# A change to a kernel

A Trainium2 kernel in raw Bass. Each change is traced through the code before it is run; then its result is given, and at the end why.

## The inputs

From the reference program:

~~~python
D_MODEL = 1024
BATCH = 1
SEQ = 256
DEPTH = 2
DEC_BATCH = 8
DEC_SEQ = 8
PAST_LEN = 256
PAGE_SIZE = 128
N_RET_LAYERS = DEPTH // 2
N_MOBA_LAYERS = DEPTH - N_RET_LAYERS
RET_HEADS = 4
RET_DK = D_MODEL // RET_HEADS
RET_DV = 2 * RET_DK
RET_VW = RET_HEADS * RET_DV
RET_CHUNK = 128
ROPE_BASE = 10000.0
MOBA_HEADS = 8
MOBA_HD = D_MODEL // MOBA_HEADS
MOBA_W = MOBA_HEADS * MOBA_HD
MOBA_BLOCK = 256
MOBA_TOPK = 3
MOBA_Q_BLOCK = 64
REL_BUCKETS = 32
REL_MAX_DIST = 128
EPS = 1e-6
kernel_name = "yoco_retention_moba_step"
_drawn_inputs = setup_inputs
def setup_inputs(seed: int = 0) -> dict:
    key = jax.random.key(seed)
    ks = jax.random.split(key, 20)
    n_pages = PAST_LEN // PAGE_SIZE
    n_used = DEC_BATCH * n_pages
    n_phys = n_used + n_used // 4
    def nrm(k, shape, scale):
        return jax.random.normal(k, shape, jnp.float32) * scale
    def gain(k, shape):
        return 1.0 + 0.02 * jax.random.normal(k, shape, jnp.float32)
    ret_in_w = 2 * RET_HEADS * RET_DK + 2 * RET_VW
    return {
        "x_prompt": nrm(ks[0], (BATCH, SEQ, D_MODEL), 1.0),
        "x_sample": nrm(ks[1], (DEC_BATCH, DEC_SEQ, D_MODEL), 1.0),
        "state_ret": nrm(ks[2], (N_RET_LAYERS, DEC_BATCH, RET_HEADS, RET_DK, RET_DV), RET_DK ** -0.5),
        "cache_k": nrm(ks[3], (n_phys, PAGE_SIZE, MOBA_HEADS, MOBA_HD), 1.0),
        "cache_v": nrm(ks[4], (n_phys, PAGE_SIZE, MOBA_HEADS, MOBA_HD), 1.0),
        "page_table": jax.random.permutation(ks[5], n_phys)[:n_used].reshape(DEC_BATCH, n_pages).astype(jnp.int32),
        "ret_norm_w": gain(ks[6], (N_RET_LAYERS, D_MODEL)),
        "ret_w_in": nrm(ks[7], (N_RET_LAYERS, D_MODEL, ret_in_w), D_MODEL ** -0.5),
        "ret_gn_w": gain(ks[8], (N_RET_LAYERS, RET_HEADS, RET_DV)),
        "ret_w_out": nrm(ks[9], (N_RET_LAYERS, RET_VW, D_MODEL), RET_VW ** -0.5),
        "kv_norm_w": gain(ks[10], (D_MODEL,)),
        "w_kv": nrm(ks[11], (D_MODEL, 2 * MOBA_W), D_MODEL ** -0.5),
        "k_norm_w": gain(ks[12], (MOBA_HD,)),
        "moba_norm_w": gain(ks[13], (N_MOBA_LAYERS, D_MODEL)),
        "moba_w_in": nrm(ks[14], (N_MOBA_LAYERS, D_MODEL, 2 * MOBA_W), D_MODEL ** -0.5),
        "q_norm_w": gain(ks[15], (N_MOBA_LAYERS, MOBA_HD)),
        "moba_w_out": nrm(ks[16], (N_MOBA_LAYERS, MOBA_W, D_MODEL), MOBA_W ** -0.5),
        "rel_bias": nrm(ks[17], (REL_BUCKETS, MOBA_HEADS), 0.5),
    }
def setup_inputs(seed=0):
    import zlib
    import numpy as np
    out = dict(_drawn_inputs(seed))
    spreads = {}
    factors = {'ret_gn_w': 5.472,
     'kv_norm_w': 2.907,
     'k_norm_w': 3.073,
     'moba_norm_w': 8.0,
     'q_norm_w': 8.0}
    for name, (base, spread) in spreads.items():
        noise = np.random.default_rng([zlib.crc32(name.encode()), seed]).standard_normal(out[name].shape)
        drawn = base * np.exp(spread * noise) if base else spread * noise
        out[name] = __import__('jax').numpy.asarray(drawn.astype(out[name].dtype))
    for name, factor in factors.items():
        out[name] = (out[name] * factor).astype(out[name].dtype)
    return out
~~~

## The kernel

This version passes the check below. Parts that the changes do not touch are left out, as marked.

~~~python
import math
from contextlib import ExitStack
import numpy as np
import concourse.bass as bass
from concourse import mybir
F32 = mybir.dt.float32
F32R = mybir.dt.float32r
I32 = mybir.dt.int32
ALU = mybir.AluOpType
ACT = mybir.ActivationFunctionType
AX = mybir.AxisListType
P = 128
D = 1024
KT = D // P
TP, TS = 256, 64
T = TP + TS
NSEQ, NEW = 8, 8
RH, DK, DV = 4, 256, 512
MH, HD = 8, 128
PAST, PAGE = 256, 128
NPG = PAST // PAGE
# ... lines 22 to 25 left out
RAW = 3
NST = 8
NCP = 4
FAR = PAST + NEW - 1
LINE = 392
TOK = [(0, P), (P, P), (TP, TS)]
# ... lines 32 to 38 left out
C_KDP = C_QD + RH * TS
# ... lines 40 to 43 left out
def shape_constants():
    half = DK // 2
# ... lines 46 to 49 left out
    scale = DK ** -0.5
# ... lines 51 to 56 left out
    same = (t[:, None] // NEW == t[None, :] // NEW) & (t[None, :] >= t[:, None])
    gap = np.maximum(t[None, :] - t[:, None], 0)
    c[:TS, C_DS:C_QD] = (np.where(same, 1, 0)[:, None, :] * np.exp(lg[None, :, None] * gap[:, None, :]) * scale).reshape(TS, -1)
    c[:, C_QD:C_KDP] = np.exp((t % NEW + 1)[None, :] * lg[:, None]).reshape(1, -1)
    for tile in range(2):
# ... lines 62 to 68 stand in the diff
    n = np.maximum(dist, 1).astype(np.float32)
    big = exact + (np.log(n / np.float32(exact)) / np.float32(math.log(MAX_DIST / exact))
                   * np.float32(BUCKETS - exact)).astype(np.int32)
# ... lines 72 to 79 stand in the diff
    return (3, 3, 3, 4, 3, 4)[n]
def tile_order(kind, a, b):
    return (2, 0, 1) if (kind, a, b) == ("mo", 1, 1) else tuple(range(TILES[kind]))
def make_schedule():
    chunks, steps, use, used = [], [], {}, [0] * 8
    def fill(bank, *key):
        use[(*key, bank)] = used[bank]
        used[bank] += 1
    tiles, tile_bank = [0], {}
    def chunk(kind, a, b, gaps):
# ... lines 90 to 97 left out
        for i in tile_order(kind, a, b):
            if i in starts:
                steps.append(("WS", c + 1, starts[i]))
            if whole == c and paired:
                at = tile_bank[c, i]
            else:
                at = tile_bank[whole, i] = tiles[0] % 3
# ... lines 105 to 120 left out
    banks = {"RP": (3,), "KT": (3, 4), "SC": (5,), "OP": (6, 7), "SF": (3, 4), "FX": (5,), "XC": (), "UP": (6, 7, 3, 4), "NA": (), "SS": (5,), "SR": (), "SG": (), "SM": (),
             "GNA": (), "US": (), "SH": (), "BT": (6,), "NORM": (7,), "QS": (), "QSS": (7,), "QR": (), "KP": (), "KS": (),
             "KX": (6, 7), "SN": (4,), "MB": (), "SE": (), "SA": (), "SD": (), "SB": (), "PV": (), "YC": (), "YT": (5,), "PG": (), "YA": (), "YB": (),
             "A": (3,), "B": (4,), "C": (6,), "W": (), "SQ": (), "NS": (), "RMS": (), "MP": (), "ME": (), "NB": (),
             "ST": (), "PN": (), "QT": (7,), "XR": ()}
    def add(*s):
        for b in banks[s[0]]:
# ... lines 128 to 138 stand in the diff
            fill(xr_bank(s[1]), *s)
        if s == ("PV", 0):
            fill(7, "OSM")
# ... lines 142 to 164 left out
    for at, step in ((0, ("XC", 3, 0)), (0, ("XC", 3, 1)), (1, ("SH", 2)), (4, ("FX", 3)), (4, ("GNA", 3)), (5, ("SG", 3)),
                     (6, ("SS", 3)), (8, ("SR", 3)), (9, ("SM", 3)), (11, ("SH", 3)), (13, ("UP", 3, 0)), (16, ("UP", 3, 1)),
                     (19, ("UP", 3, 2)), (22, ("UP", 3, 3)), (24, ("US", 3))):
# ... lines 168 to 185 left out
    g = [(mid[n], end[n]) for n in range(MH)]
    for c in range(4):
        chunk("mq", c, 0, g[2 * c:2 * c + 2])
    g = [[] for _ in range(30)]
# ... lines 190 to 205 stand in the diff
    g[29] += [("SD", 0), ("SD", 1)]
    g = halves(g)
# ... lines 208 to 211 left out
    for n, at in enumerate((6, 6, 9, 9, 12, 12, 15, 15, 21, 21, 24, 24, 27, 27, 30, 30)):
# ... lines 213 to 220 left out
        for lag, kind in ((4, "A"), (7, "B"), (9, "C")):
# ... lines 222 to 225 left out
    for n, at in enumerate((27, 28, 30, 30, 31, 31)):
# ... lines 227 to 237 left out
def build(nc, a):
# ... lines 239 to 241 left out
    with ctx:
        def sb(name, shape, dt=F32, stack=ctx):
            return stack.enter_context(nc.sbuf_tensor(name, shape, dt))
        def sem(name):
            return ctx.enter_context(nc.semaphore(name))
# ... lines 247 to 255 left out
        scr = sb("scr", [P, KT, T], F32, shared)
# ... lines 257 to 264 left out
        ident, own = eye[:, 0:P], eye[:, P:P + 4]
        wcols = sb("wcols", [P, 48])
# ... lines 267 to 270 left out
        W_RET, W_KV, W_MOBA, W_GN, W_Q = 0, 8, 16, 24, 40
# ... lines 272 to 327 left out
        cache = mb("cache", [P, NCP, D])
        mkT = mb("mkT", [P, MH, T])
        mqT = mb("mqT", [P, MH, T])
        mvp = mb("mvp", [P, 2, D])
        mvs = mb("mvs", [P, D])
        rows = mb("rows", [P, 3, 512])
        ktc = mb("ktc", [P, 2, MH, P])
        tb = mb("tb", [P, MH, TP])
        bs = mb("bs", [P, 2, PAST + NEW])
        bn = mb("bn", [P, 4, TS])
# ... lines 338 to 350 stand in the diff
        key_sq = scr.ap().rearrange("p k t -> p (k t)")[:, 0:512]
        th = rows.ap().rearrange("p t e -> p (t e)").rearrange("p (s x) -> p s x", s=2)[:, :, 0:T]
# ... lines 353 to 355 left out
        rsq, nmxs, dens = small[:, 0:20], small[:, 20:24], small[:, 24:28]
# ... lines 357 to 359 left out
        bank = [ctx.enter_context(nc.psum_tensor(f"bank{i}", [P, 512], F32)) for i in range(8)]
# ... lines 361 to 363 left out
        scratch = nc.dram_tensor("bias_lines", (P, MH, LINE), F32, kind="Internal").ap()
# ... lines 365 to 371 left out
        bank_read = [sem(f"bank_read{i}") for i in range(8)]
# ... lines 373 to 395 left out
        act_steps, dve_steps, pool_steps = sem("act_steps"), sem("dve_steps"), sem("pool_steps")
        table_loaded, knw_loaded, pages_loaded = sem("table_loaded"), sem("knw_loaded"), sem("pages_loaded")
# ... lines 398 to 403 stand in the diff
        pv_done = sem("pv_done")
        key_sq_done, key_sum_done, kss_done = sem("key_sq_done"), sem("key_sum_done"), sem("kss_done")
        rows_stored, pair_half = sem("rows_stored"), sem("pair_half")
        sa_max, sa_exp, sa_done = sem("sa_max"), sem("sa_exp"), sem("sa_done")
# ... lines 408 to 410 left out
        q_done, gate_done, tanh_done = sem("q_done"), sem("gate_done"), sem("tanh_done")
        yf_done, yfs_done = sem("yf_done"), sem("yfs_done")
        stored = sem("stored")
        class Steps:
            def __init__(self, eng, s):
                self.eng, self.s, self.n = eng, s, 0
            def __call__(self, ins):
                ins.then_inc(self.s, 1)
                self.n += 1
            def wait(self):
                self.eng.wait_ge(self.s, self.n)
        def await_free(pe, b, *key):
            if use[(*key, b)]:
                pe.wait_ge(bank_read[b], use[(*key, b)])
        def await_full(eng, b, *key):
            eng.wait_ge(bank_full[b], use[(*key, b)] + 1)
        def await_read(eng, b, *key):
            eng.wait_ge(bank_read[b], use[(*key, b)] + 1)
        def await_lo(eng, c, n):
            if c == 0 and n == 3:
# ... lines 431 to 446 stand in the diff
        lo_parts = [s for s in steps if s[0] in ("YB", "PG")]
        def y_hi(*step):
# ... lines 449 to 451 left out
        def await_ret_over(eng):
            for s in range(RH * NSEQ - NST, RH * NSEQ):
                eng.wait_ge(st_stored[s % NST], 16 * (s // NST + 1))
            eng.wait_ge(fin_stored, 16 * RH)
            eng.wait_ge(y_lo_done, RH)
# ... lines 457 to 477 left out
        def chunk_source(c):
            kind, h, i = chunks[c]
            if kind in PAIRED:
                src, off = {"rv": (a["ret_w_in"][0], 2 * RH * DK), "mk": (a["w_kv"], 0), "mv": (a["w_kv"], D),
# ... lines 482 to 489 left out
            src, off = {"mq": (a["moba_w_in"][0], 0), "mg": (a["moba_w_in"][0], D)}[kind]
# ... lines 491 to 504 left out
        def _(sp):
            n_stored = [0]
            skew = MH * LINE - 1
# ... lines 508 to 510 left out
            def load_chunk(c):
# ... lines 512 to 516 left out
                to, src = chunk_view(w_raw, c, c % RAW), chunk_source(c)
                sp.dma_start(to, src).then_inc(w_loaded[c % RAW], 16)
            def load_state(s):
# ... lines 520 to 523 left out
                elif s < 3:
                    await_full(sp, KT - 1, "X", KT - 1)
# ... lines 526 to 533 left out
            def load_pair(pair):
                load_state(2 * pair)
                load_state(2 * pair + 1)
            def store_pair(pair):
# ... lines 538 to 552 stand in the diff
            sp.dma_start(st[:, 1, 0:D // 2], x_rows[1][:, 0:D // 2]).then_inc(x_loaded[1], 16)
            sp.dma_start(st[0:TS, 2, 0:D // 2], x_rows[2][:, 0:D // 2]).then_inc(x_loaded[2], 16)
            sp.dma_start(to[:, 2:4], src[:, 2:4]).then_inc(first_w_loaded, 16)
            sp.dma_start(st[:, 1, D // 2:D], x_rows[1][:, D // 2:D]).then_inc(x_rest[0], 16)
            sp.dma_start(st[0:TS, 2, D // 2:D], x_rows[2][:, D // 2:D]).then_inc(x_rest[1], 16)
            sp.dma_start(to[:, 0:2], src[:, 0:2]).then_inc(second_w_loaded, 16)
            sp.dma_start(to[:, 4:8], src[:, 4:8]).then_inc(w_loaded[0], 16)
# ... lines 560 to 566 left out
            for step in steps:
                kind = step[0]
                if kind == "CHUNK":
# ... lines 570 to 577 left out
                    if 6 <= c < 10:
                        if c == 6:
                            sp.wait_ge(line_stored, 16)
                        r0 = P // 4 * (c - 6)
# ... lines 582 to 621 left out
                elif kind == "UP":
                    pair = 4 * step[1] + step[2]
# ... lines 624 to 635 left out
                elif kind == "ME" and 1 <= step[1] <= NCP:
                    if step[1] == 1:
                        sp.wait_ge(pages_loaded, 16)
                        await_ret_over(sp)
                        sp.dma_start(knw[:, :], bass.AP(a["k_norm_w"].tensor, 0, [[0, P], [1, HD]])).then_inc(knw_loaded, 16)
                    load_page(step[1] - 1)
# ... lines 642 to 651 stand in the diff
                        load_page(n + 3)
                    if n == 10:
                        await_full(sp, 5, "QSS")
                        sp.dma_start(tb[:, :, :], bass.AP(scratch.tensor, FAR - P, [[skew, P], [LINE, MH], [1, TP]]))\
                            .then_inc(tb_loaded, 16)
                elif kind == "KX" and step[1] % 2 == 0:
                    p = step[1] // 2
                    for t, (c0, m) in enumerate(TOK):
                        await_read(sp, *tile_use("mk", 3 * p + t))
                        sp.dma_start(k_out[t][:, 512 * p:512 * p + 512], rows[0:m, t, :]).then_inc(rows_stored, 16)
# ... lines 662 to 680 left out
        def _(pe):
            def close(mm, b):
                mm.then_inc(bank_full[b], 1)
# ... lines 684 to 759 left out
            for step in steps:
# ... lines 761 to 861 left out
                elif kind == "UP":
                    h, pair = step[1:]
# ... lines 864 to 868 left out
                    for q in range(4):
                        rows_at = slice(32 * q, 32 * q + 32)
# ... lines 871 to 885 left out
                elif kind == "QS":
                    g = step[1]
                    pe.wait_ge(q_sq_done, 4 * g + 4)
                    if g == 0:
                        pe.wait_ge(wide_cleared, 1)
                        await_free(pe, 5, "QSS")
# ... lines 892 to 894 left out
                    if g:
# ... lines 896 to 898 left out
                        close(mm, 5)
                elif kind == "QT":
                    await_read(pe, 5, "QSS")
                    await_free(pe, 7, *step)
# ... lines 903 to 944 stand in the diff
                        key_columns(i, 1)
                    for i in range(2):
                        close(key_columns(i, 2), 6 + i)
                elif kind == "SN":
# ... lines 949 to 959 stand in the diff
                    pe.wait_ge(sa_done, pair + 1)
# ... lines 961 to 968 stand in the diff
                    if m == 0:
# ... lines 970 to 981 stand in the diff
                elif kind == "PN":
                    pe.wait_ge(pads_cleared, 1)
                    await_read(pe, sb_bank(3), "SB", 3)
# ... lines 985 to 991 left out
                elif kind == "YT":
                    await_free(pe, 5, *step)
# ... lines 994 to 1027 left out
        def _(act):
# ... lines 1029 to 1050 left out
            for step in steps:
# ... lines 1052 to 1083 left out
                elif kind == "ST":
# ... lines 1085 to 1089 left out
                    if n == 0:
                        act.wait_ge(sums_done, 2)
                        act.activation(rms[:, 0:2], rms[:, 0:2], ACT.Sqrt, bias=eps[:, 0:1], scale=1.0 / D).then_inc(roots_done, 1)
                        act.activation(rms[0:TS, 2:3], rms[0:TS, 2:3], ACT.Sqrt, bias=eps[0:TS, 0:1], scale=1.0 / D)\
                            .then_inc(roots_done, 1)
                    act.activation(xn_hi[:, ks_at, T:T + TS], xn_lo[:, ks_at, TP:T].bitcast(F32), ACT.Copy).then_inc(stack_done, 1)
                elif kind == "RP":
                    for kt in range(4, KT):
                        keep(kt)
                elif kind == "ME":
# ... lines 1100 to 1112 stand in the diff
                    done(act.activation(rms[:, 3:4], eps[:, 0:1], ACT.Sqrt))
                    flat = scr.ap().rearrange("p k t -> p (k t)")
                    act.wait_ge(x_loaded[0], 16)
                    done(act.activation(flat[:, 0:D], st[:, 0, :], ACT.Square, accum_out=rms[:, 0:1]))
                    act.wait_ge(wrow_turned, 1)
                    act.activation(wcols[:, 0:8], bank[3][:, 384:392], ACT.Copy).then_inc(wcols_done, 1)
                    act.wait_ge(x_loaded[1], 16)
                    done(act.activation(flat[:, D:D + D // 2], st[:, 1, 0:D // 2], ACT.Square, accum_out=rms[:, 1:2]))
                elif kind == "NORM":
                    def scaled(kt):
                        if kt < 2:
                            await_read(act, kt, "X", kt)
                        else:
                            await_full(act, kt, "X", kt)
                        src = xT[:, kt, :] if kt < 2 else bank[kt][:, 0:T]
                        act.activation(xn_hi[:, kt, 0:T], src, ACT.Copy,
                                       scale=wcols[:, W_RET + kt:W_RET + kt + 1]).then_inc(x_hi_done, 1)
# ... lines 1130 to 1155 left out
                elif kind == "TILE":
                    c, i, b = step[1:]
                    what, h, part = chunks[c]
                    if what in ("rq", "ro") and i == 1 and (what == "ro" or h) and part == 0 and (what == "rq" or h == 0):
                        last = h - 1 if what == "rq" else RH - 1
# ... lines 1161 to 1279 left out
                elif kind == "SH":
# ... lines 1281 to 1284 left out
                    act.activation(y_parts(h)[0], y_now(h), ACT.Copy).then_inc(y_hi_done, 1)
                elif kind == "MB":
                    await_ret_over(act)
                elif kind == "QR":
                    await_full(act, 5, "QSS")
                    act.activation(q_rows, bank[5][:, 0:TP + P], ACT.Copy).then_inc(bank_read[5], 1)
                elif kind == "QT":
                    await_full(act, 7, *step)
                    roots = rsq[:, 0:16].rearrange("p (i j t) -> p t j i", i=2, j=4)
                    for t in range(2):
                        act.activation(roots[:, t], bank[7][:, P * t:P * t + P].rearrange("p (j m) -> p j m", m=32)[:, :, 0:2],
                                       ACT.Sqrt, bias=eps[:, 1:2])
# ... lines 1297 to 1316 stand in the diff
                    b = sb_bank(p)
# ... lines 1318 to 1328 stand in the diff
                    await_full(act, xr_bank(n), *step)
                    act.wait_ge(pv_done, 13 + t)
                    act.activation(residual(n), bank[xr_bank(n)][0:m, :], ACT.Copy).then_inc(bank_read[xr_bank(n)], 1)
                elif kind == "YC":
                    await_full(act, 7, "OSM")
                    act.activation(ops, bank[7][:, :], ACT.Copy).then_inc(bank_read[7], 1)
                elif kind == "A":
                    h = step[1]
                    act.wait_ge(a_max, h + 1)
                    for n, cols in enumerate((slice(0, TP), slice(TP, TP + P))):
                        ins = act.activation(pp[:, h % 2, cols], pp[:, h % 2, cols], ACT.Exp, bias=nmx[:, h % 2, n:n + 1],
                                             accum_out=den[:, h % 2, n:n + 1])
                    ins.then_inc(a_exp, 1)
# ... lines 1342 to 1363 left out
        def _(dve):
# ... lines 1365 to 1396 left out
            for step in steps:
# ... lines 1398 to 1578 left out
                elif kind == "FX":
                    await_full(dve, 5, *step)
                    for g in range(2):
                        new = scr[:, 0:4, TP + TS // 2 * g:TP + TS // 2 * g + TS // 2].rearrange("p e (j t) -> p e j t", j=4)
                        out = bank[5][:, :].rearrange("p (e j x) -> p e j x", e=4, j=4)
                        ins = dve.tensor_copy(new, out[:, :, :, NEW * g:NEW * g + NEW])
# ... lines 1585 to 1606 left out
                elif kind == "SG":
# ... lines 1608 to 1610 left out
                    for e in range(4):
                        w = wcols[:, W_GN + 4 * h + e:W_GN + 4 * h + e + 1]
                        ins = dve.scalar_tensor_tensor(scr[:, e, :], scr[:, e, :], w, gs[:, e, :], ALU.mult, ALU.mult)
# ... lines 1614 to 1632 left out
                elif kind == "BT":
                    await_full(dve, 6, *step)
                    done(dve.memset(line[:, :], MASKED))
                    done.wait()
                    dve.tensor_copy(line[:, 0:FAR + 1], bank[6][0:MH, 0:FAR + 1]).then_inc(bank_read[6], 1)
                elif kind == "QT":
                    await_read(dve, 7, *step)
                    done(dve.reciprocal(rsq[:, :], rsq[:, :]))
# ... lines 1641 to 1691 stand in the diff
                    if h == 0:
                        dve.wait_ge(tb_loaded, 16)
# ... lines 1694 to 1697 left out
                    dve.scalar_tensor_tensor(pp[:, h % 2, TP:TP + P], bank[3][:, TP:TP + P], rsq[:, 2 * h:2 * h + 1],
                                             tb[:, h, P:TP], ALU.mult, ALU.add).then_inc(bank_read[3], 1)
                    await_read(dve, 3, *step)
                    dve.tensor_reduce(nmx[:, h % 2, 0:1], pp[:, h % 2, 0:TP], AX.X, ALU.max, negate=True)
                    dve.tensor_reduce(nmx[:, h % 2, 1:2], pp[:, h % 2, TP:TP + P], AX.X, ALU.max, negate=True).then_inc(a_max, 1)
                    dve.wait_ge(a_exp, h + 1)
                    done(dve.reciprocal(den[:, h % 2, :], den[:, h % 2, :]))
                    done.wait()
# ... lines 1706 to 1722 left out
                elif kind == "PG":
# ... lines 1724 to 1726 left out
                    for n in range(2):
                        at = slice(32 * n, 32 * n + 32)
                        ins = dve.scalar_tensor_tensor(yfs[:, hs, at], bank[5][:, TP * n:TP * n + TP].rearrange("p (h m) -> p h m", h=MH)[:, hs, :],
                                                       0.5, scr[:, hs, TP:T][:, :, at], ALU.mult, ALU.mult)
                    ins.then_inc(yfs_done, 1)
# ... lines 1732 to 1735 left out
        def _(pool):
# ... lines 1737 to 1740 left out
            done.wait()
            pool.memset(eps[:, 1:2], EPS * HD).then_inc(eps_done, 1)
            pool.wait_ge(eps_done, 1)
            pool.memset(s2_lo[TS:P, :].bitcast(F32), 0.0).then_inc(s2_lo_cleared, 1)
# ... lines 1745 to 1750 stand in the diff
            for step in steps:
                kind = step[0]
                if kind == "TILE" and chunks[step[1]][0] in ("rq", "rk") and step[2] == 1:
# ... lines 1754 to 1773 left out
                    ins = pool.tensor_tensor(dst[:, 1, :], x1, x2, ALU.add)
                    ins.then_inc(rot_done, 1)
                    pool.wait_ge(rot_done, 2 * h + qk + 1)
                elif kind == "KT":
# ... lines 1778 to 1782 left out
                    for d in range(2):
                        ins = pool.tensor_tensor(qz_at(d), qT[:, d, TP:T].rearrange("p (g j t) -> p g j t", g=2, j=4), dec,
                                                 ALU.mult)
                    ins.then_inc(qz_done, 1)
                elif kind == "SQ" and step[1] in (1, 3, 5):
                    kt = step[1]
                    pool.wait_ge(sq_done, RH + kt + 1)
                    for n in range(1, 3 if kt > 1 else 2):
                        if n == 2:
                            pool.wait_ge(pair_sum_done, kt - 1)
                        pool.tensor_tensor(scr[:, kt, :], scr[:, kt, :], scr[:, kt - n, :], ALU.add).then_inc(pair_sum_done, 1)
                elif kind == "MB":
                    await_ret_over(pool)
                    done(pool.memset(pick[:, :], 0.0))
                    done.wait()
                    pool.memset(pick[:, 1:2], 1.0)
# ... lines 1799 to 1809 stand in the diff
                        at = TS // 2 * (u // 2)
                        ins = pool.tensor_tensor(bn[:, u, at:at + TS // 2].rearrange("p (b t) -> p b t", b=4),
                                                 bs[:, u % 2, PAST:PAST + NEW].rearrange("p (o t) -> p o t", o=1)
                                                 .broadcast_to((P, 4, NEW)),
                                                 own.rearrange("p (b o) -> p b o", o=1).broadcast_to((P, 4, NEW)), ALU.add)
                    ins.then_inc(bn_done, 1)
# ... lines 1816 to 1834 left out
~~~

## The check

Each version is built for the chip and then run in the instruction-level simulator with its race detector on. The run must end, and the outputs must be finite and agree with the reference within bounds. A version can fail by a data race, a semaphore race, a deadlock, NaN or inf, wrong values, a read of memory that it has not written, or a refusal by the build. The simulator fills memory that was never written with NaN and refuses most reads of bytes that still belong to an earlier tile.

## Change 1, to the kernel above

~~~diff
--- before.py
+++ after.py
@@ -62,7 +62,8 @@
         tok = tile * P + np.arange(P)
         c[:, C_KDP + tile * RH:C_KDP + (tile + 1) * RH] = np.exp((TP - 1 - tok)[:, None] * lg[None, :]) * scale
     c[:TS, C_KDS:C_KDS + RH] = np.exp((NEW - 1 - t % NEW)[:, None] * lg[None, :]) * scale
-    own = np.arange(P)[:, None] % 32 // NEW == np.arange(4)[None, :]
+    r = np.arange(P)
+    own = (2 * (r // 32 % 2) + r // NEW % 2)[:, None] == np.arange(4)[None, :]
     eye = np.concatenate([np.eye(P), np.ones((P, P)), np.where(own, 0, MASKED)], axis=1)
     dist = FAR - np.arange(FAR + 1)
     exact = BUCKETS // 2
@@ -72,8 +73,10 @@
     bucket = np.where(dist < exact, dist, np.minimum(big, BUCKETS - 1))
     hot = (bucket[None, :] == np.arange(BUCKETS)[:, None])
     return c.astype(np.float32), eye.astype(np.float32), hot.astype(np.float32)
-def kp_banks(n):
-    return (6, 7) if n % 2 else (3, 4)
+PS_BANKS = (3, 4, 5, 6)
+def key_page(n):
+    q, s, pg = n // 4, n % 4 // 2, n % 2
+    return NPG * (4 * (q // 2) + 2 * s + q % 2) + pg
 def sb_bank(pair):
     return (6, 3, 5, 5)[pair]
 def xr_bank(n):
@@ -128,11 +131,9 @@
             fill(b, *s)
         if s[0] == "XC" and s[2] == 0:
             fill(5, "UR", s[1])
-        if s[0] == "KS" and s[1] % 4 == 0:
-            fill(5, "PS", s[1] // 4)
-        if s[0] == "KP":
-            for b in kp_banks(s[1]):
-                fill(b, *s)
+        if s[0] == "KS" and s[1] % 2 == 0:
+            for b in PS_BANKS:
+                fill(b, "PS", s[1] // 2)
         if s[0] == "SB":
             fill(sb_bank(s[1]), *s)
         if s[0] == "XR":
@@ -190,16 +191,14 @@
     g[0].append(("ME", 7))
     g[3] += [("QS", 1), ("QR",)]
     g[5].append(("QT",))
-    for n in range(8):
-        at = 2 + 3 * n
-        if n:
-            g[at].append(("KS", n - 1))
-        if n == 4:
-            g[at].append(("SE",))
-        g[at] += [("KP", 2 * n), ("KP", 2 * n + 1)]
-    g[16].append(("KX", 0))
-    g[18].append(("KX", 1))
-    g[26].append(("KS", 7))
+    for n, at in enumerate((0, 1, 2, 3, 6, 7, 8, 9, 12, 13, 14, 15, 18, 19, 20, 21)):
+        g[at].append(("KP", n))
+    for q, at in enumerate((5, 11, 17, 23)):
+        g[at].append(("KS", q))
+    g[12].append(("SE", 0))
+    g[24].append(("SE", 1))
+    g[14].append(("KX", 0))
+    g[16].append(("KX", 1))
     g[26].append(("KX", 2))
     g[27].append(("KX", 3))
     g[28] += [("SN",), ("SA", 0), ("SA", 1)]
@@ -338,13 +337,17 @@
         ps = mb("ps", [P, 2, T])
         ptn = mb("ptn", [P, 4, P])
         wide = mb("wide", [P, 16, P])
-        spread = wide.ap().rearrange("p n (b x) -> p n b x", x=32)[:, :, :, 0:NEW]
+        slots = wide.ap().rearrange("p n (b x) -> p n b x", x=32)
         flat_ktc = ktc.ap().rearrange("p s h k -> p s (h k)")
         pp = flat_ktc[:, 0, 0:2 * (TP + P)].rearrange("p (s k) -> p s k", s=2)
         pt = flat_ktc[:, 1, 0:2 * (TP + P)].rearrange("p (s k) -> p s k", s=2)
         yf = flat_ktc[:, :, 2 * (TP + P):D]
+        flat_scr = scr.ap().rearrange("p k t -> p (k t)")
+        ktc2 = flat_scr[:, DV:DV + 2 * D].rearrange("p (g x k) -> p g x k", g=2, k=P)
+        late_ps = flat_scr[:, 6 * T:8 * T].rearrange("p (s t) -> p s t", s=2)
+        own_q = mvp[:, :, D // 2:D].rearrange("p u (x) -> p u x")
         flat_sqs = mvp[:, 0, 0:4 * P]
-        sqs = flat_sqs.rearrange("p (g h m) -> p g h m", g=2, m=32)
+        sqs = flat_sqs.rearrange("p (g u h s x m) -> p g u h s x m", g=2, u=2, h=2, s=2, x=2)
         q_rows = mvp[:, 1, 0:TP + P]
         ops = ps.ap().rearrange("p s t -> p (s t)")[:, 0:4 * P]
         yfs = wide.ap().rearrange("p n k -> p (n k)")[:, 0:4 * P].rearrange("p (h i) -> p h i", h=MH)
@@ -398,6 +401,8 @@
         line_stored, lines_stored = sem("line_stored"), sem("lines_stored")
         bias_loaded, tb_loaded, bn_done = sem("bias_loaded"), sem("tb_loaded"), sem("bn_done")
         wide_cleared, pads_cleared = sem("wide_cleared"), sem("pads_cleared")
+        wide_filled, wide_reset, kt_done, own_q_done = sem("wide_filled"), sem("wide_reset"), sem("kt_done"), sem("own_q_done")
+        own_q_cleared = sem("own_q_cleared")
         q_sq_done = sem("q_sq_done")
         cache_loaded = [sem(f"cache_loaded{i}") for i in range(NCP)]
         ks_done = sem("ks_done")
@@ -431,16 +436,20 @@
                 eng.wait_ge(first_lo_done, 1)
             else:
                 eng.wait_ge(w_lo_done, 4 * c + n if c else (2, 1, 3)[n])
-        def await_ks(eng, n):
-            b = n // 2
-            if n < 0:
-                return
-            if b % 4 == 3:
-                await_full(eng, 5, "PS", b // 4)
+        def await_ks(eng, q):
+            if q % 2:
+                await_full(eng, PS_BANKS[-1], "PS", q // 2)
             else:
-                eng.wait_ge(ks_done, b + 1 - (b + 1) // 4)
+                eng.wait_ge(ks_done, q // 2 + 1)
         def window(n, bb):
             return wide[:, n, 24 * bb:24 * bb + 32]
+        def keys_turned(n):
+            at = ktc if n % 4 < 2 else ktc2
+            return at[:, n % 2, :, :]
+        def scores_at(p):
+            return ps[:, p, :] if p < 2 else late_ps[:, p - 2, :]
+        def page_loaded(n):
+            return 64 * (n // NCP + 1) if n < 16 else 64 * (16 // NCP) + 16 * ((n - 16) // NCP + 1)
         def x_pieces(c):
             return KT // 2 if chunks[c][0] in PAIRED else KT
         hi_parts = [s for s in steps if s[0] in ("YA", "PG")]
@@ -538,15 +547,20 @@
                 store_state(2 * pair)
                 store_state(2 * pair + 1)
             def load_page(n):
-                m, vals = n % 16, n >= 16
+                m, vals = (n - 16, True) if n >= 16 else (key_page(n), False)
                 if n >= 16 + NCP:
                     sp.wait_ge(pv_done, n - 15 - NCP)
                 elif n >= NCP:
-                    await_full(sp, kp_banks(n - NCP)[1], "KP", n - NCP)
+                    sp.wait_ge(kt_done, n - NCP + 1)
                 page = sp.value_load(pages[0:1, m:m + 1], min_val=0, max_val=a["cache_k"].shape[0] - 1)
-                src = a["cache_v"] if vals else a["cache_k"]
-                sp.dma_start(cache[:, n % NCP, :], src[bass.ds(page, 1)].rearrange("o p h d -> p (o h d)"))\
-                    .then_inc(cache_loaded[n % NCP], 16)
+                if vals:
+                    sp.dma_start(cache[:, n % NCP, :], a["cache_v"][bass.ds(page, 1)].rearrange("o p h d -> p (o h d)"))\
+                        .then_inc(cache_loaded[n % NCP], 16)
+                    return
+                src = a["cache_k"][bass.ds(page, 1)].rearrange("o (c i) h d -> i (o c) (h d)", i=32)
+                for g in range(4):
+                    sp.dma_start(cache[32 * g:32 * g + 32, n % NCP, :].rearrange("p (c x) -> p c x", c=4), src[:, :, 256 * g:256 * g + 256])\
+                        .then_inc(cache_loaded[n % NCP], 16)
             to, src = chunk_view(w_raw, 0, 0), chunk_source(0)
             sp.dma_start(st[:, 0, :], x_rows[0]).then_inc(x_loaded[0], 16)
             sp.dma_start(ident, a["c_eye"][:, 0:P]).then_inc(eye_loaded, 16)
@@ -642,10 +656,11 @@
                 elif kind == "ME" and step[1] == 5:
                     sp.wait_ge(lines_stored, 64)
                     for h in range(MH):
-                        r0 = 32 * (h % 4)
-                        sp.dma_start(bs[r0:r0 + 32, h // 4, :],
-                                     bass.AP(scratch.tensor, h * LINE + FAR - PAST, [[0, 4], [skew, NEW], [1, PAST + NEW]]))\
-                            .then_inc(bias_loaded, 16)
+                        for s in range(2):
+                            r0 = 64 * (h % 2) + 32 * s + 16 * (h // 2 % 2)
+                            sp.dma_start(bs[r0:r0 + 16, h // 4, :],
+                                         bass.AP(scratch.tensor, h * LINE + FAR - PAST, [[0, 2], [skew, NEW], [1, PAST + NEW]]))\
+                                .then_inc(bias_loaded, 16)
                 elif kind == "KP":
                     n = step[1]
                     if n:
@@ -903,42 +918,39 @@
                     for t in range(3):
                         mm = pe.transpose(bank[7][:, P * t:P * t + P], q_rows[:, P * t:P * t + P], ident)
                     close(mm, 7)
-                elif kind == "KP":
-                    n = step[1]
-                    pe.wait_ge(cache_loaded[n % NCP], 16 * (n // NCP + 1))
-                    for h in range(MH):
-                        b = kp_banks(n)[h // 4]
-                        if h % 4 == 0:
-                            await_free(pe, b, *step)
-                        mm = pe.transpose(bank[b][:, P * (h % 4):P * (h % 4) + P], cache[:, n % NCP, P * h:P * h + P], ident)
-                        if h % 4 == 3:
-                            close(mm, b)
                 elif kind == "KS":
-                    b = step[1]
-                    for n in range(2 * b, 2 * b + 2):
-                        for kp_bank in kp_banks(n):
-                            await_read(pe, kp_bank, "KP", n)
-                    if b % 4 == 0:
-                        await_free(pe, 5, "PS", b // 4)
-                    for half_at in range(2):
-                        for j in range(4):
-                            h = 4 * half_at + j
-                            mm = pe.matmul(bank[5][32 * j:32 * j + 32, PAST * half_at:PAST * half_at + PAST],
-                                           window(2 * h + b // 4, b % 4), ktc[:, :, h, :],
-                                           start=b % 4 == 0 and half_at == 0, stop=b % 4 == 3 and half_at == 1,
-                                           skip_group_check=True)
-                    if b % 4 == 3:
-                        close(mm, 5)
+                    q = step[1]
+                    pe.wait_ge(kt_done, 4 * q + 4)
+                    pe.wait_ge(wide_filled, MH)
+                    if q % 2 == 0:
+                        for b in PS_BANKS:
+                            await_free(pe, b, "PS", q // 2)
+                    last = {}
+                    for e in range(4):
+                        for s in range(2):
+                            at = 32 * (2 * s + q % 2) - NEW * (q % 2)
+                            for h in range(2):
+                                for g in range(4):
+                                    rows_at, c0 = slice(32 * g, 32 * g + 32), 32 * (2 * h + s)
+                                    keys_of = (ktc, ktc2)[s][rows_at, :, 4 * h + e, :]
+                                    last[g] = pe.matmul(bank[PS_BANKS[g]][c0:c0 + 32, 0:PAST], wide[rows_at, 8 * h + 2 * e + q // 2, at:at + 32],
+                                                        keys_of, start=q % 2 == 0 and e == 0, stop=q % 2 == 1 and e == 3,
+                                                        skip_group_check=True)
+                    if q % 2:
+                        for g in range(4):
+                            close(last[g], PS_BANKS[g])
                     else:
-                        mm.then_inc(ks_done, 1)
+                        last[3].then_inc(ks_done, 1)
                 elif kind == "KX":
                     c = step[1]
                     for t in range(3):
                         await_read(pe, *tile_use("mk", 3 * (c // 2) + t))
                     def key_columns(i, t):
-                        c0, m = TOK[t]
+                        c0 = TOK[t][0]
                         at = 256 * (c % 2) + P * i
-                        return pe.transpose(bank[6 + i][:, c0:c0 + m], rows[0:m, t, at:at + P], ident[0:m, 0:m])
+                        return pe.transpose(bank[6 + i][:, c0:c0 + P], rows[:, t, at:at + P], ident)
+                    if c == 0:
+                        pe.wait_ge(pads_cleared, 1)
                     for i in range(2):
                         await_free(pe, 6 + i, *step)
                         key_columns(i, 0)
@@ -949,11 +961,14 @@
                     await_free(pe, 4, *step)
                     await_read(pe, 6, "KX", 3)
                     await_read(pe, 7, "KX", 3)
+                    pe.wait_ge(own_q_done, 2)
                     for u in range(4):
-                        for j in range(4):
-                            h, c0 = 4 * (u % 2) + j, TP + 32 * (u // 2)
-                            mm = pe.matmul(bank[4][32 * j:32 * j + 32, TS * u:TS * u + TS], mqT[:, h, c0:c0 + 32], mkT[:, h, TP:T],
-                                           start=True, stop=True)
+                        for x in range(2):
+                            for j in range(4):
+                                h, s = 4 * (u % 2) + 2 * x + j // 2, j % 2
+                                at = P * (h % 4) + TS * (u // 2) + 32 * s
+                                mm = pe.matmul(bank[4][32 * j:32 * j + 32, TS * u:TS * u + TS], own_q[:, u % 2, at:at + 32], mkT[:, h, TP:T],
+                                               start=x == 0, stop=x == 1, skip_group_check=True)
                     close(mm, 4)
                 elif kind == "SB":
                     pair = step[1]
@@ -961,8 +976,8 @@
                     b = sb_bank(pair)
                     await_free(pe, b, *step)
                     for pg in range(2):
-                        pe.transpose(bank[b][:, P * pg:P * pg + P], ps[:, pair % 2, P * pg:P * pg + P], ident)
-                    close(pe.transpose(bank[b][0:TS, PAST:PAST + P], ps[:, pair % 2, PAST:T], ident), b)
+                        pe.transpose(bank[b][:, P * pg:P * pg + P], scores_at(pair)[:, P * pg:P * pg + P], ident)
+                    close(pe.transpose(bank[b][0:TS, PAST:PAST + P], scores_at(pair)[:, PAST:T], ident), b)
                 elif kind == "PV":
                     m = step[1]
                     b, pg = m // 2, m % 2
@@ -970,12 +985,12 @@
                         await_free(pe, 7, "OSM")
                     if m % 8 == 0:
                         await_read(pe, sb_bank(2 * (m // 8) + 1), "SB", 2 * (m // 8) + 1)
-                    pe.wait_ge(cache_loaded[(16 + m) % NCP], 16 * ((16 + m) // NCP + 1))
+                    pe.wait_ge(cache_loaded[(16 + m) % NCP], page_loaded(16 + m))
                     for half_at in range(2):
                         u = 2 * (b // 4) + half_at
                         for j in range(4):
                             h = 4 * half_at + j
-                            mm = pe.matmul(bank[7][32 * j:32 * j + 32, P * u:P * u + P], window(8 * half_at + 4 * pg + j, b % 4),
+                            mm = pe.matmul(bank[7][32 * j:32 * j + 32, P * u:P * u + P], window(8 * half_at + 4 * (j // 2) + 2 * pg + j % 2, b % 4),
                                            cache[:, (16 + m) % NCP, P * h:P * h + P], start=m == 0 and half_at == 0, stop=False,
                                            skip_group_check=True)
                     mm.then_inc(pv_done, 1)
@@ -1100,13 +1115,9 @@
                     head = step[1]
                     await_read(act, *tile_use("mq", head))
                     act.activation(tb[:, head, :], ps[:, head % 2, 0:TP], ACT.Square)
-                    act.activation(sqs[:, :, head, :], ps[:, head % 2, TP:T].rearrange("p (g m) -> p g m", g=2), ACT.Square)\
+                    act.activation(sqs[:, :, head // 4, head % 2, :, head // 2 % 2, :],
+                                   ps[:, head % 2, TP:T].rearrange("p (g s m) -> p g s m", g=2, s=2), ACT.Square)\
                         .then_inc(q_sq_done, 1)
-                    if head == 0:
-                        act.wait_ge(wide_cleared, 1)
-                    act.activation(spread[:, 2 * head:2 * head + 2, :, :],
-                                   ps[:, head % 2, TP:T].rearrange("p (g b t) -> p g b t", g=2, t=NEW), ACT.Copy,
-                                   scale=wcols[:, W_Q:W_Q + 1])
                     act.activation(mqT[:, head, :], ps[:, head % 2, :], ACT.Copy, scale=wcols[:, W_Q:W_Q + 1])\
                         .then_inc(q_done, 1)
                 elif kind == "X":
@@ -1297,20 +1308,13 @@
                     ins = act.activation(rsq[:, 16:20], bank[7][:, TP:TP + P].rearrange("p (j m) -> p j m", m=32)[:, :, 0],
                                          ACT.Sqrt, bias=eps[:, 1:2])
                     ins.then_inc(bank_read[7], 1)
-                elif kind == "KP":
-                    n = step[1]
-                    b = kp_banks(n)[1]
-                    await_full(act, b, *step)
-                    await_ks(act, n - 2)
-                    act.activation(ktc[:, n % 2, 4:8, :], bank[b][:, :].rearrange("p (h k) -> p h k", h=4), ACT.Copy)\
-                        .then_inc(bank_read[b], 1)
                 elif kind == "KX":
                     await_full(act, 7, *step)
                     act.activation(mkT[:, 2 * step[1] + 1, :], bank[7][:, 0:T], ACT.Copy).then_inc(bank_read[7], 1)
                 elif kind == "SA":
                     p = step[1]
                     act.wait_ge(sa_max, p + 1)
-                    act.activation(ps[:, p % 2, :], ps[:, p % 2, :], ACT.Exp, bias=nmxs[:, p:p + 1],
+                    act.activation(scores_at(p), scores_at(p), ACT.Exp, bias=nmxs[:, p:p + 1],
                                    accum_out=dens[:, p:p + 1]).then_inc(sa_exp, 1)
                 elif kind == "SB":
                     p = step[1]
@@ -1318,11 +1322,13 @@
                     await_full(act, b, *step)
                     if p == 0:
                         act.wait_ge(pads_cleared, 1)
+                        act.wait_ge(wide_reset, 2)
                     if p == 2:
                         act.wait_ge(pv_done, 8)
-                    act.activation(spread[:, 8 * (p % 2):8 * (p % 2) + 8, :, :],
-                                   bank[b][:, 0:PAST].rearrange("p (n b t) -> p n b t", b=4, t=NEW), ACT.Copy)
-                    act.activation(ptn[0:TS, p, :], bank[b][0:TS, PAST:PAST + P], ACT.Copy).then_inc(bank_read[b], 1)
+                    act.activation(wide[:, 8 * (p % 2):8 * (p % 2) + 8, :].rearrange("p (x y) (s m k) -> p x (y s) m k", x=2, s=2, m=2)[:, :, :, :, 0:NEW],
+                                   bank[b][:, 0:PAST].rearrange("p (y s x m t) -> p x (y s) m t", y=4, s=2, x=2, t=NEW), ACT.Copy)
+                    act.activation(ptn[0:TS, p, :].rearrange("p (x y m) -> p x y m", x=2, y=4),
+                                   bank[b][0:TS, PAST:PAST + P].rearrange("p (y x m) -> p x y m", x=2, y=4), ACT.Copy).then_inc(bank_read[b], 1)
                 elif kind == "XR":
                     n = step[1]
                     t, m = n // 2, TOK[n // 2][1]
@@ -1641,51 +1647,51 @@
                     done.wait()
                 elif kind == "KP":
                     n = step[1]
-                    b = kp_banks(n)[0]
-                    await_full(dve, b, *step)
-                    await_ks(dve, n - 2)
-                    dve.tensor_copy(ktc[:, n % 2, 0:4, :], bank[b][:, :].rearrange("p (h k) -> p h k", h=4))\
-                        .then_inc(bank_read[b], 1)
+                    dve.wait_ge(cache_loaded[n % NCP], page_loaded(n))
+                    if n >= 4:
+                        await_ks(dve, n // 4 - 1)
+                    dve.transpose(keys_turned(n), cache[:, n % NCP, :].rearrange("p (c x j) -> p x c j", c=4, j=32)).then_inc(kt_done, 1)
                 elif kind == "KX":
                     await_full(dve, 6, *step)
                     dve.tensor_copy(mkT[:, 2 * step[1], :], bank[6][:, 0:T]).then_inc(bank_read[6], 1)
                 elif kind == "SE":
-                    await_full(dve, 5, "PS", 0)
-                    dve.wait_ge(bias_loaded, 16 * MH)
-                    for u in range(2):
-                        ins = dve.scalar_tensor_tensor(ps[:, u, 0:PAST], bank[5][:, PAST * u:PAST * u + PAST],
-                                                       rsq[:, 16 + u:17 + u], bs[:, u, 0:PAST], ALU.mult, ALU.add)
-                    ins.then_inc(bank_read[5], 1)
+                    half = step[1]
+                    dve.wait_ge(bias_loaded, 32 * MH)
+                    for b in PS_BANKS:
+                        await_full(dve, b, "PS", half)
+                    for x in range(2):
+                        for u in range(2):
+                            b, p = PS_BANKS[2 * u + x], 2 * half + u
+                            to = scores_at(p)[:, 0:PAST]
+                            dve.scalar_tensor_tensor(to, bank[b][:, 0:PAST], rsq[:, 16 + p:17 + p], to if x else bs[:, u, 0:PAST],
+                                                     ALU.mult, ALU.add).then_inc(bank_read[b], 1)
+                        if x == 0:
+                            await_read(dve, PS_BANKS[0], "PS", half)
+                            await_read(dve, PS_BANKS[2], "PS", half)
                 elif kind == "SA":
                     p = step[1]
                     r = rsq[:, 16 + p:17 + p]
                     if p == 0:
                         dve.wait_ge(bn_done, 1)
                         await_full(dve, 4, "SN")
-                    if p >= 2:
-                        await_full(dve, sb_bank(p - 2), "SB", p - 2)
-                        await_full(dve, 5, "PS", 1)
-                        at = PAST * (p - 2)
-                        ins = dve.scalar_tensor_tensor(ps[:, p % 2, 0:PAST], bank[5][:, at:at + PAST], r, bs[:, p % 2, 0:PAST],
-                                                       ALU.mult, ALU.add)
-                        if p == 3:
-                            ins.then_inc(bank_read[5], 1)
-                    ins = dve.scalar_tensor_tensor(ps[:, p % 2, PAST:T], bank[4][:, TS * p:TS * p + TS], r, bn[:, p, :],
+                    ins = dve.scalar_tensor_tensor(scores_at(p)[:, PAST:T], bank[4][:, TS * p:TS * p + TS], r, bn[:, p, :],
                                                    ALU.mult, ALU.add)
                     if p == 3:
                         ins.then_inc(bank_read[4], 1)
                         await_read(dve, 4, "SN")
-                        await_read(dve, 5, "PS", 1)
                     else:
                         done(ins)
                         done.wait()
-                    dve.tensor_reduce(nmxs[:, p:p + 1], ps[:, p % 2, :], AX.X, ALU.max, negate=True).then_inc(sa_max, 1)
+                    if p % 2 == 0:
+                        for x in range(2):
+                            await_read(dve, PS_BANKS[2 * x + 1], "PS", p // 2)
+                    dve.tensor_reduce(nmxs[:, p:p + 1], scores_at(p), AX.X, ALU.max, negate=True).then_inc(sa_max, 1)
                 elif kind == "SD":
                     p = step[1]
                     dve.wait_ge(sa_exp, p + 1)
                     done(dve.reciprocal(dens[:, p:p + 1], dens[:, p:p + 1]))
                     done.wait()
-                    dve.tensor_scalar(ps[:, p % 2, :], ps[:, p % 2, :], dens[:, p:p + 1], None, ALU.mult).then_inc(sa_done, 1)
+                    dve.tensor_scalar(scores_at(p), scores_at(p), dens[:, p:p + 1], None, ALU.mult).then_inc(sa_done, 1)
                 elif kind == "A":
                     h = step[1]
                     await_full(dve, 3, *step)
@@ -1745,6 +1751,17 @@
             pool.wait_ge(s2_lo_cleared, 1)
             cos, sin = cst[:, C_COS:C_COS + T], cst[:, C_SIN:C_SIN + T]
             part = slice(3 * CW // 4, CW)
+            def spread_queries(h):
+                g, x = h // 2, h // 2 % 2
+                pool.wait_ge(q_done, h + 1)
+                for e in range(4):
+                    done.wait()
+                    ins = pool.tensor_copy(slots[32 * g:32 * g + 32, 8 * (h % 2) + 2 * e:8 * (h % 2) + 2 * e + 2, :, 16 * x:16 * x + NEW],
+                                           mqT[32 * e:32 * e + 32, h, TP:T].rearrange("p (n b t) -> p n b t", n=2, t=NEW))
+                    if e < 3:
+                        done(ins)
+                ins.then_inc(wide_filled, 1)
+                pool.wait_ge(wide_filled, h + 1)
             pool.wait_ge(w_hi_done, 4)
             pool.tensor_tensor(w_lo[:, 0, part], w_raw[:, 0, part], w_hi[:, 0, part].bitcast(F32), ALU.subtract)\
                 .then_inc(first_lo_done, 1)
@@ -1799,11 +1816,25 @@
                     pool.memset(wide[:, :, :], 0.0).then_inc(wide_cleared, 1)
                     pool.wait_ge(wide_cleared, 1)
                     pool.memset(mvs[TS:P, :], 0.0)
+                    pool.memset(rows[TS:P, 2, :], 0.0)
                     pool.memset(ptn[TS:P, :, :], 0.0).then_inc(pads_cleared, 1)
                     pool.wait_ge(pads_cleared, 1)
                     done(pool.memset(bn[:, :, :], MASKED))
-                elif kind == "ME" and step[1] == MH - 1:
-                    pool.wait_ge(bias_loaded, 16 * MH)
+                elif kind == "ME" and step[1] < MH - 1:
+                    spread_queries(step[1])
+                elif kind == "KS" and step[1] == 3:
+                    await_ks(pool, 3)
+                    for g in (1, 3):
+                        pool.memset(slots[32 * g:32 * g + 32, :, :, 16:16 + NEW], 0.0).then_inc(wide_reset, 1)
+                elif kind == "ME":
+                    spread_queries(step[1])
+                    pool.memset(own_q, 0.0).then_inc(own_q_cleared, 1)
+                    pool.wait_ge(own_q_cleared, 1)
+                    for x in range(2):
+                        pool.tensor_copy(own_q.rearrange("p u (x h n k) -> p x u h n k", x=2, h=2, n=4)[:, x, :, :, :, 16 * x:16 * x + 16],
+                                         mqT[:, :, TP:T].rearrange("p (u x h) (n k) -> p x u h n k", u=2, x=2, n=4)[:, x, :, :, :, :])\
+                            .then_inc(own_q_done, 1)
+                    pool.wait_ge(bias_loaded, 32 * MH)
                     pool.wait_ge(own_loaded, 16)
                     done.wait()
                     for u in range(4):
~~~

### Trace

1. Hunks in order.
- `own`: new row-to-sequence mask.
- `kp_banks` removed; `PS_BANKS = (3,4,5,6)` and `key_page` added.
- Schedule: PS fills four banks at KS 0 and KS 2; KP at g[0..21]; KS at 5, 11, 17, 23; SE 0 at 12, SE 1 at 24; KX 0 and 1 at 14 and 16.
- Views: `slots`, `ktc2` and `late_ps` in `scr`, `own_q` in `mvp`, new `sqs` shape.
- Five new semaphores; `await_ks`, `page_loaded`.
- SP: four DMAs per key page; 16 bias DMAs.
- PE: KP removed; KS row-tiled into banks 3 to 6; KX reads 128 rows; SN uses `own_q`; SB and PV re-indexed.
- ACT: `spread` copy and KP removed; new SB copies.
- DVE: KP is `dve.transpose`; SE takes both halves.
- POOL: `spread_queries`, `wide_reset`, `own_q`, pad of `rows`.

2. Do the `cache_loaded` counts match? A key page gives 4×16 = 64. `page_loaded(0)`=64, (5)=128, (15)=256, (16)=272, (31)=320. Slot reuse: `sp.wait_ge(kt_done, n - NCP + 1)` covers n=4..19, so value page 16 waits for transpose 12. KP n loads page n+3 after kt_done ≥ n; ME 1..4 load pages 0..3, and the lines that avoid a repeat are partly left out. One page is in flight per slot semaphore, so the counts are unambiguous.

3. Is the DVE transpose legal and right? The Trainium skill, "VectorE: DVE Perf Modes", says it transposes 32×32 blocks, SBUF to SBUF. Partition 32g+i holds token 32c+i, columns 256g..256g+255. The input `p x c j` is [128,8,4,32]; the output is [128,8,128]; both have 1024 elements. Block (x,c) lands at key columns 32c.., with partition 32g+j holding dimension 32x+j. So x = 4h+e for head 2g+h, matching `4 * h + e` in KS. Reuse of `ktc`/`ktc2` waits on `await_ks(dve, n // 4 - 1)`: n=4 and 12 wait ks_done 1 and 2; n=8 waits bank 6 full.

4. Does `ks_done` on `last[3]` cover all KS matmuls? The Trainium skill, "TensorE: Matmul & The Clock Gate", says matmuls start and finish in program order, and g=3 is issued last. Each row tile g has its own bank. `start` at e=0 covers each quadrant c0 = 32(2h+s) once per bank, so no group clears another.

5. Window contents. KS q=0, s=0 reads columns 0..31 of slot b=0: queries at 16x..16x+7, the rest zero. For q=1, s=0, at=24 covers 24..55, and slot b=1 lands at rows 8+16x. Columns 24..31 are zero. Row = 64·… matches r0 = 64(h%2)+32s+16x and `own` = 2s + (r//8)%2. Banks 2u and 2u+1 have disjoint nonzero rows, and SE sums them. `key_page(n)` gives sequence 4(q//2)+2s+q%2, which agrees with slot `q // 2`, b = 2s+q%2.

6. Is `wide` cleared before `spread_queries`? Both are on POOL, with `pool.wait_ge(wide_cleared, 1)` in MB between them. Copies are chained by `done.wait()` and `wide_filled`. KS waits `wide_filled` ≥ 8. `wide_reset` follows `await_ks(pool, 3)`, and SB 0 waits for 2; partitions of g=0,2 hold only columns 0..7, which the ACT copy addresses as k 0..7 of each 32-column run of (s m k), k=32. The values close.

7. Do `ktc2` and `late_ps` overlap? `flat_scr` has 2560 columns. `ktc2` is 512..2559; `late_ps` is 1920..2559. SE 1 writes `late_ps` after `await_full` of all four PS banks for half 1, so KS 3 has read `ktc2`. The DVE's own earlier writes are covered through kt_done → PE → bank_full. `key_sq` is 0..511, disjoint.

8. Who else uses `scr` in these columns? The PG step reads `scr[:, hs, TP:T]` over heads, and `th` sits in `rows`, so a gate step writes `scr[:, h, :]`. Those writes must follow SB 2 and SB 3 reading `late_ps` (rows 6, 7) and KS 3 reading `ktc2` (rows 1..7). The diff adds no wait for this; the gate lines and their schedule are left out. Earlier, `scr` holds the SQ squares; the first `ktc2` write is KP 2 on DVE, which waits only on `cache_loaded`. The DVE consumers of those squares are left out too.

9. Does the `own_q` memset collide with an earlier access? `own_q` = `mvp[:, :, 512:1024]`. `flat_sqs` = `mvp[:,0,0:512]` and `q_rows` = `mvp[:,1,0:384]` are disjoint. `mvp` is later filled with values over all D columns; that writer must follow SN's read of `own_q` at g[28]. Those lines are left out. SN on PE precedes later chunk matmuls, so an evacuation after a later bank_full is ordered.

10. `own_q` layout: (x h n k) with k=32; the copy fills 16x..16x+15 from 16 tokens (two sequences). SN takes at = 128(h%4)+64(u//2)+32s, consistent. In SN, x=0 for u=1 has `start=True` in bank 4 after u=0's group has finished, so only finished groups lose their bits. The two POOL copies write disjoint bytes after `own_q_cleared`.

11. Is `ps` safe at SE 0? SE 0 writes `ps[:, u, 0:PAST]`, which ME uses for queries. ACT reads `ps` in ME 7 with `q_done`; POOL waits `q_done`, then `wide_filled` → KS → bank full → SE. Ordered. `rsq[:,16+p]` comes from QT on DVE with `done.wait()`. The second SE pass waits on bank_read of banks 3 and 5. SA 0 waits on banks 4 and 6 before its reduce.

12. Bank fills. PS 0 fills 3..6 at g[5]; PE blocks on PS 1 at g[17] until SE 0 (g[12]) reads. KX 0 at g[14] and KX 1 at g[16] use bank 6 between SE 0 and PS 1; KX 2 follows SE 1. Bank 5: QSS is read by QR at g[3], before KS 0. KS 0 needs `wide_filled` 8 from ME 7 at g[0]. DVE KP 4 at g[6] waits KS 0 at g[5]. No cycle appears.

13. KX now writes P columns for t=2: `bank[6+i][:, 256:384]`, inside 512. It reads `rows[64:128, 2, :]`, zeroed in MB before `pads_cleared`. The memset `rows[TS:P, 2, :]` carries no increment of its own; the following `ptn` memset does, as for `mvs`. Both touch partitions 64..127 on the same cores, and the Trainium skill, "TensorE: Matmul & The Clock Gate", gives GpSimd as per-core FIFO. The key evacuation writing `rows[0:m]` is left out.

14. The ACT SB copy uses four free dims (x, ys, m, t), the transpose three; whether the build accepts four on ACT is not stated in the Trainium skill. The passing POOL `qz` operand has three.

15. Weighing. No printed line gives a certain fault; counts, layouts and bank orders close. The riskiest new access is `ktc2`/`late_ps` in `scr`; their mutual overlap is closed by SE's `await_full(dve, b, "PS", half)`, while ordering against the gate writes rests on left-out lines. The operand of step 14 is the other open risk. The forecast is a pass, with a race or a build refusal as alternatives.

Verdict before the run: it passes the check (chance of passing: 50 in 100).

### Result

The version failed with a data race.

~~~text
RaceCondition: Serialization hazard (Pool instruction with Q7 core 2 writing SBUF partitions 32-47 then Pool instruction with Q7 core 0 writing SBUF partitions 32-47): the earlier instruction is Pool instruction #122 and engine Pool is only synchronized with Pool instructions through #116 when the current instruction issues; two Q7 cores both reading, or both writing, the same 16 SBUF partitions at the same time can corrupt data and hang the Pool engine (seen on trn2 hardware). Make the Pool engine wait for the earlier instruction's completion before it issues the current one.
Earlier instruction:
I-7632 :  PL TensorTensor out=[dt.float32@bn_set+224:[[256, 128], [1, 32]]] in=[dt.float32@bs_set+520:[[528, 128], [0, 4], [1, 8]], dt.float32@eye_set+128:[[132, 128], [1, 4], [0, 8]]] op=AluOpType.add  update:S[bn_done]++1
Current instruction:
I-7634 :  PL Memset wait:S[bank_full6]>=26 out=[dt.float32@wide_set+65552:[[2048, 32], [32, 64], [1, 8]]] mode=Const constant=0  update:S[wide_reset]++1
~~~

## Trying a fix

The message names two Pool writers of partitions 32-47 at once. Pool #122 is the last `bn` add of `ME` 7, over 128 partitions from 0, so core 2 serves 32-47. The current instruction is the first new `wide_reset` memset, starting at partition 32, so core 0 serves them. `await_ks(pool, 3)` waits only for bank 6, a PE event; `SN` and the `bn` adds do not feed `KS` 3, so nothing on Pool completes #122. Pool's last own wait, `own_q_cleared`, matches #116. The added memsets in `KS` 3 set this off. A repair has to wait for `bn_done` there, after the adds had the whole key phase to finish. The same slip threatens after the memsets: a later full-width Pool instruction, likely in left-out lines, needs `wide_reset` at 2 first.

~~~diff
--- before.py
+++ after.py
@@ -1825,6 +1825,8 @@
                 elif kind == "KS" and step[1] == 3:
                     await_ks(pool, 3)
+                    pool.wait_ge(bn_done, 1)
                     for g in (1, 3):
                         pool.memset(slots[32 * g:32 * g + 32, :, :, 16:16 + NEW], 0.0).then_inc(wide_reset, 1)
+                    pool.wait_ge(wide_reset, 2)
                 elif kind == "ME":
                     spread_queries(step[1])
~~~

`bn_done` rises once, on the last `bn` add, issued earlier on Pool, so the wait covers #122 and cannot deadlock. The two memsets give core 0 different partitions, 32-47 and 96-111, so they need no wait between them, and the closing wait counts exactly their two increments. The remaining risk is a fault hidden behind this one: `own_q` against the value writer, or `late_ps` against gate writes in `scr`, both resting on left-out lines. Chance of passing: 70 in 100.

The patched version passed the check.

The run confirms that the wait on `bn_done` supplies the missing completion; nothing was run on a chip. It also shows that the check asks for no wait between the two memsets. The closing wait on `wide_reset` was not tested alone and rests on a guess at left-out Pool lines; it may be surplus order. "Pool's last own wait, `own_q_cleared`" is false: a `done.wait()` stands after it in `ME` 7, counting only earlier `done` increments. The change stays whole.

## Why change 1 failed

The rule is that two Q7 cores must not both read, or both write, the same 16 partitions at the same time, even in different tensors. It comes from the message, and the Trainium skill, "GPSIMD Engine Reference", agrees that consecutive Pool instructions are no barrier between cores. Before the change no printed Pool write to a 32-partition range followed the `bn` adds. The message reports corruption and hangs on trn2.

The trace in hindsight. Step 6 reached the line and closed it with "`wide_reset` follows `await_ks(pool, 3)`, and SB 0 waits for 2". It checked the PE reader before the memset and the ACT writer after it, but not the preceding Pool instruction. It did not ask whether Pool work on other tensors can conflict. Step 15's "No printed line gives a certain fault" was therefore false, and the `scr` access that it called riskiest was not the one that failed.

The printed code showed the gap: no printed Pool line waits on `bn_done` or `own_q_done` between ME 7 and KS 3. `spread_queries` also puts `done.wait()` between 32-partition copies to disjoint bytes, which step 6 noted as "chained" without asking why.

Step 13 holds: its two memsets start at the same partition, so the same core serves each 16 partitions in both and its queue orders them. It asked which cores serve the pair, and step 6 needed the same question for the `bn` add and the `wide_reset` memset. The open risks of steps 8, 9 and 14 stand unchanged in the patched version and did not fail there. The counts of steps 2 and 7 recount correctly.

To carry over. When a change adds or moves a Pool instruction, count the cores from the start partition of each operand. Compare it with the Pool instructions before and after it, in any tensor. Where a different core writes the partitions that it writes, or reads the partitions that it reads, check that the earlier instruction is known to be complete before Pool issues the later one. Where the same core serves them in both, its queue orders the two, and this rule asks for no wait. A wait on another engine's semaphore does not by itself supply that order.
